# A change to a kernel

A Trainium2 kernel in raw Bass. Each change is traced through the code before it is run; then its result is given, and at the end why.

## The inputs

From the reference program:

~~~python
D_MODEL = 2048
BATCH = 1
SEQ = 256
DEPTH = 1
CHUNK = 64
EPS = 1e-6
A_HEADS = 8
A_DK = 128
A_DV = 128
A_CONV = 4
A_QK = A_HEADS * A_DK
A_V = A_HEADS * A_DV
B_HEADS = 4
B_DK = 128
B_DV = 256
B_GATE_RANK = 16
B_GATE_NORM = 16.0
B_QK = B_HEADS * B_DK
B_V = B_HEADS * B_DV
N_GROUPS = 4
EXP_PER_GROUP = 8
N_EXPERTS = N_GROUPS * EXP_PER_GROUP
TOPK_IN_GROUP = 2
D_FF_EXPERT = 512
ROW_BLOCK = 128
IN_SPLITS = (A_QK, A_QK, A_V, A_V, A_HEADS, A_HEADS,
             B_QK, B_QK, B_V, B_V, B_GATE_RANK, D_MODEL, D_MODEL)
IN_COLS = 2 * A_QK + 2 * A_V + 2 * A_HEADS + 2 * B_QK + 2 * B_V + B_GATE_RANK + 2 * D_MODEL
kernel_name = "hybrid_gdn_gla_hiermoe_block"
_drawn_inputs = setup_inputs
def setup_inputs(seed: int = 0) -> dict:
    key = jax.random.key(seed)
    ks = jax.random.split(key, 24)
    L, D = DEPTH, D_MODEL
    nrm = jax.random.normal
    dt = jnp.exp(jax.random.uniform(ks[4], (L, A_HEADS)) * (jnp.log(0.1) - jnp.log(0.001)) + jnp.log(0.001))
    return {
        "x": nrm(ks[0], (BATCH, SEQ, D), jnp.float32),
        "norm_mix": 1.0 + 0.01 * nrm(ks[1], (L, D)),
        "w_in": nrm(ks[2], (L, D, IN_COLS)) * D ** -0.5,
        "conv_a": nrm(ks[3], (L, A_CONV, 2 * A_QK + A_V)) * A_CONV ** -0.5,
        "a_log": jnp.log(jax.random.uniform(ks[5], (L, A_HEADS), minval=1.0, maxval=16.0)),
        "dt_bias": dt + jnp.log(-jnp.expm1(-dt)),
        "a_norm": 1.0 + 0.01 * nrm(ks[6], (L, A_DV)),
        "w_gk2": nrm(ks[7], (L, B_GATE_RANK, B_QK)) * B_GATE_RANK ** -0.5,
        "b_gk": 0.1 * nrm(ks[8], (L, B_QK)),
        "b_norm": 1.0 + 0.01 * nrm(ks[9], (L, B_DV)),
        "w_oa": nrm(ks[10], (L, A_V, D)) * A_V ** -0.5,
        "w_ob": nrm(ks[11], (L, B_V, D)) * B_V ** -0.5,
        "w_out": nrm(ks[12], (L, D, D)) * D ** -0.5,
        "norm_ffn": 1.0 + 0.01 * nrm(ks[13], (L, D)),
        "w_rg": nrm(ks[14], (L, D, N_GROUPS)) * D ** -0.5,
        "b_rg": 0.01 * nrm(ks[15], (L, N_GROUPS)),
        "w_re": nrm(ks[16], (L, D, N_GROUPS, EXP_PER_GROUP)) * D ** -0.5,
        "b_re": 0.01 * nrm(ks[17], (L, N_GROUPS, EXP_PER_GROUP)),
        "w1": nrm(ks[18], (L, N_EXPERTS, D, D_FF_EXPERT)) * D ** -0.5,
        "w3": nrm(ks[19], (L, N_EXPERTS, D, D_FF_EXPERT)) * D ** -0.5,
        "w2": nrm(ks[20], (L, N_EXPERTS, D_FF_EXPERT, D)) * D_FF_EXPERT ** -0.5,
        "norm_final": 1.0 + 0.01 * nrm(ks[21], (D,)),
    }
def setup_inputs(seed=0):
    import zlib
    import numpy as np
    out = dict(_drawn_inputs(seed))
    spreads = {}
    factors = {'norm_mix': 3.005,
     'a_norm': 8.0,
     'b_norm': 4.419,
     'norm_ffn': 3.853,
     'b_rg': 64.0,
     'b_re': 39.336,
     'norm_final': 30.522}
    for name, (base, spread) in spreads.items():
        noise = np.random.default_rng([zlib.crc32(name.encode()), seed]).standard_normal(out[name].shape)
        drawn = base * np.exp(spread * noise) if base else spread * noise
        out[name] = __import__('jax').numpy.asarray(drawn.astype(out[name].dtype))
    for name, factor in factors.items():
        out[name] = (out[name] * factor).astype(out[name].dtype)
    return out
~~~

## The kernel

This version passes the check below. Parts that the changes do not touch are left out, as marked.

~~~python
from contextlib import ExitStack
import concourse.bass as bass
from concourse import mybir
F32 = mybir.dt.float32
F32R = mybir.dt.float32r
I32 = mybir.dt.int32
ALU = mybir.AluOpType
ACT = mybir.ActivationFunctionType
AX = mybir.AxisListType
P = 128
D = 2048
SEQ = 256
NM = SEQ // P
KT = D // P
CB = 512
NC = D // CB
HT = KT // 2
SLOT = HT * CB
CT = 4
CHUNK = CT * CB
HALF = D // 2
BCH = KT // CT
EPS = 1e-6
A_HEADS, A_D, TAPS = 8, 128, 4
B_HEADS, B_DK, B_DV, RANK = 4, 128, 256, 16
GATE_NORM = 16.0
GH = 4
NG = A_HEADS // GH
GU = GH * NM
QSCALE = float(A_D) ** -0.5
AQ = A_HEADS * A_D
BQK, BV = B_HEADS * B_DK, B_HEADS * B_DV
C_AQ, C_AK, C_AV, C_AZ = 0, AQ, 2 * AQ, 3 * AQ
C_BETA = 4 * AQ
C_BQ = C_BETA + 2 * A_HEADS
C_BK = C_BQ + BQK
C_BV = C_BK + BQK
C_BG = C_BV + BV
C_LR = C_BG + BV
C_MA = C_LR + RANK
C_MB = C_MA + D
NSM = 2 * A_HEADS + RANK
LEVELS = [1 << i for i in range(7)]
GROUPS, EPG = 4, 8
NE = GROUPS * EPG
FF = 512
FT = FF // P
CAP = 64
PAIRS = NE // 2
NEG = -3.0e38
SMALL = 16 * 12
PRE = 2
BLOCKS = ([("gla", i, C_BQ + CB * i) for i in (2, 3, 0, 1, 4, 5)]
          + [("gdn0", i, c) for i, c in enumerate((C_AQ, C_AK, C_AV, C_AZ))]
          + [("gdn1", i, c + CB) for i, c in enumerate((C_AQ, C_AK, C_AV))]
          + [("gateB", i, C_MB + CB * i) for i in range(PRE)]
          + [("gdn1", 3, C_AZ + CB)]
          + [("gateA", i, C_MA + CB * i) for i in range(NC)])
def by_channel(b):
    which, i, _ = BLOCKS[b]
    return (which == "gla" and i < 2) or (which in ("gdn0", "gdn1") and i < 3)
def evicted(b):
    same = sum(by_channel(c) == by_channel(b) for c in range(b + 1))
    return ("zT" if by_channel(b) else "z"), same
Z_BLOCKS = sum(not by_channel(b) for b in range(len(BLOCKS)))
RING_A = 4
NSPLIT = 3
RAW_M = 3
RING_M = 8
MS = 2 * CT * CB
# ... lines 71 to 76 stand in the diff
             + [f"{w}{b}" for b in LEVELS[1:] for w in ("Tt", "Y", "dU") if b > 2 or w != "Tt"]
             + ["u0", "wT", "S", "v1", "oi", "o", "oaT"])
STEPS = GLA_STEPS + [f"{s}.{g}" for g in range(NG) for s in GDN_STEPS]
FIRST_BLOCKS = 2
SPAN_BLOCKS = [7, 4 + PRE, 1 + NC]
SPANS = [
    {"small": 1, "smallT": 0, "cw": 1, "blrT": 2, "gc": 1, "gkT": 6, "lv_eye": 2, "lv1": 2, "lv2": 1,
     "lv4": 2, "lv8": 1, "lv16": 2, "lv32": 1, "lv64": 2, "kd": 1, "bo1": 3},
] + [
    {f"{k}.0": v for k, v in
     {"gcb": 9, "ssq": 2, "vtok": 1, "khT": 1, "PT": 1, "dU2": 1, "dU4": 1, "dU8": 1, "dU16": 1, "dU32": 1,
      "dU64": 1, "Y1": 1, "o": 3}.items()},
    {f"{k}.1": v for k, v in
     {"gcb": 8, "ssq": 1, "vtok": 1, "khT": 1, "PT": 0, "dU2": 1, "dU4": 1, "dU8": 1, "dU16": 1, "dU32": 1,
      "dU64": 1, "Y1": 1, "o": 2}.items()},
]
def fillers():
    out = {s: [] for s in STEPS}
    q = FIRST_BLOCKS * BCH
    for span, blocks in zip(SPANS, SPAN_BLOCKS):
        assert sum(span.values()) == blocks * BCH, span
        for s in STEPS:
            n = span.get(s, 0)
            out[s] = out[s] + list(range(q, q + n))
            q += n
    assert q == len(BLOCKS) * BCH
    return out
FILL = fillers()
def build(nc, x, norm_mix, w_in, conv_a, a_log, dt_bias, a_norm, w_gk2, b_gk, b_norm, w_oa, w_ob, w_out,
          norm_ffn, w_rg, b_rg, w_re, b_re, w1, w3, w2, norm_final, y):
    x_v = x[0].rearrange("(m p) d -> p m d", p=P)
    y_v = y[0].rearrange("(m p) d -> p m d", p=P)
    win_v = w_in[0].rearrange("(p k) n -> p k n", k=KT)
    wout_v = w_out[0].rearrange("(k p) n -> p k n", p=P)
    woa_v = w_oa[0].rearrange("(k p) n -> p k n", p=P)
    wob_v = w_ob[0].rearrange("(k p) n -> p k n", p=P)
    w1_v = w1[0].rearrange("e (p k) f -> e p (k f)", k=KT)
    w3_v = w3[0].rearrange("e (p k) f -> e p (k f)", k=KT)
    w2_v = w2[0].rearrange("e (p t) n -> e p (t n)", t=FT)
    w2_h = w2[0].rearrange("e (p t) n -> e p t n", t=FT)
    with ExitStack() as ctx:
        semaphores = {}
        def sem(name):
            if name not in semaphores:
                semaphores[name] = ctx.enter_context(nc.semaphore(name))
            return semaphores[name]
        FREE = 53200
        ARENA = nc.sbuf_base + (-nc.sbuf_base) % 32
        arena = ctx.enter_context(nc.sbuf_tensor("arena", [P, FREE], F32))
        rounds_i = ctx.enter_context(nc.sbuf_tensor("rounds_i", [P, 2], I32))
        def cut(at, size):
            return arena[:, at:at + size], at + size
        def split_tensor(name, at, size):
            t = nc.alloc_sbuf_tensor_at(name, [P, size], F32R, offset=ARENA + 4 * at)
            return t[:, :]
        H0 = 0
        hTh = split_tensor("hT_hi", H0, KT * SEQ).rearrange("p (k t) -> p k t", k=KT)
        H1 = H0 + KT * SEQ
        hTl = split_tensor("hT_lo", H1, KT * SEQ).rearrange("p (k t) -> p k t", k=KT)
        OAB = H1 + KT * SEQ
        oaT_f, at = cut(OAB, A_HEADS * SEQ)
        obT_f, at = cut(at, A_HEADS * SEQ)
        oaT = oaT_f.rearrange("p (k t) -> p k t", k=A_HEADS)
        obT = obT_f.rearrange("p (k t) -> p k t", k=A_HEADS)
        RM = at
        MIX = 6 * NM * CB + 12840 + 4 * NM * CB
        RA = RM + MIX
        ringA, at = cut(RA, RING_A * CHUNK)
        ringA = ringA.rearrange("p (s n) -> p s n", s=RING_A)
        w_hi, w_lo = [], []
        SPLIT0 = RA + RAW_M * CHUNK
        for i in range(RING_A):
            w_lo.append(split_tensor(f"w_lo{i}", RA + i * CHUNK, CHUNK))
        for i in range(NSPLIT):
            w_hi.append(split_tensor(f"w_hi{i}", at, CHUNK))
# ... lines 152 to 158 stand in the diff
        ident, at = cut(at, P)
        upT, at = cut(at, P)
        ones, at = cut(at, P)
        iota, at = cut(at, CAP)
        identc, at = cut(at, P // 2)
        MASKS = at
        mask = {}
        for b in LEVELS:
            mask[b], at = cut(at, P)
        wsm, at = cut(at, KT * (GROUPS + NE))
        cw, at = cut(at, 3 * A_HEADS * TAPS)
        zs, at = cut(at, NM * NSM)
        nmix, at = cut(at, KT)
        nffn, at = cut(at, KT)
        anorm, at = cut(at, 1)
        bnorm, at = cut(at, 2)
        bgk, at = cut(at, B_HEADS)
        alog, at = cut(at, A_HEADS)
        dtb, at = cut(at, A_HEADS)
        half16 = NM * A_HEADS
        beta, at = cut(at, half16)
        gdec, at = cut(at, half16)
        xa, at = cut(at, half16)
        na, at = cut(at, half16)
        gcol, at = cut(at, half16)
        gdif, at = cut(at, half16)
        eg, at = cut(at, half16)
        ekd, at = cut(at, half16)
        bhalf, at = cut(at, half16)
        beg, at = cut(at, half16)
        ss1, at = cut(at, NM)
        rstd, at = cut(at, NM)
        rstdh, at = cut(at, NM)
        ssqk, at = cut(at, 16)
        rqk, at = cut(at, 16)
        rms, at = cut(at, 16)
        rmf, at = cut(at, 16)
        pw, at = cut(at, 16)
        ss2, at = cut(at, NM)
        rstd2, at = cut(at, NM)
        nfft, at = cut(at, KT)
        ssp, at = cut(at, NM * NC)
        bias, at = cut(at, GROUPS + NE)
        rbc, at = cut(at, SEQ)
        rbcq, at = cut(at, SEQ)
        rdiag, at = cut(at, NM * P)
        brg, bre = bias[:, 0:GROUPS], bias[:, GROUPS:GROUPS + NE]
        assert at <= FREE, at
        zs3 = zs.rearrange("p (m c) -> p m c", m=NM)
        def mh(t):
            return t.rearrange("p (m h) -> p m h", m=NM)
        at = RM
        Z1_AT = at
        Z1, at = cut(at, 6 * NM * CB)
        TEMPS = at
        LAST = RM + MIX - 4 * NM * CB
        Z0, _ = cut(LAST, 4 * NM * CB)
        xs0 = Z0.rearrange("p (m d) -> p m d", m=NM)
        gateA = xs0
        names = {}
        def temps(base, sizes):
            at = base
            for n, s in sizes:
                names[n], at = cut(at, s)
# ... lines 223 to 231 left out
        convw = arena[0:TAPS, TEMPS:TEMPS + 3 * AQ]
# ... lines 233 to 242 left out
        at = RM + EARLY_SLOTS * MS
# ... lines 244 to 247 left out
        sqs, at = cut(at, CB)
        assert at <= RA, (at, RA)
        h2, _ = cut(H1, NM * D)
        h2 = h2.rearrange("p (m k c) -> p m k c", m=NM, k=KT)
        at = SPLIT0
        xeT, at = cut(at, KT * P)
        xeT = xeT.rearrange("p (k s) -> p k s", k=KT)
# ... lines 255 to 259 left out
        aT, at = cut(at, FT * P)
        hid, at = cut(at, FF)
# ... lines 262 to 265 left out
        sel, at = cut(at, NM * P)
        pos, at = cut(at, NM * NE)
        Wt, at = cut(at, NM * NE)
        Mt, at = cut(at, NM * NE)
        assert at <= consts, (at, consts)
        selg, at = cut(RM + (EARLY_SLOTS + 2) * MS, NM * P)
        assert at <= SPLIT0, (at, SPLIT0)
        nfin, junk = ringM[0][:, 0:D], ringM[1]
        xn = ringM[2][:, 0:NM * HALF].rearrange("p (m n) -> p m n", m=NM)
        at = MASKS
# ... lines 276 to 285 left out
        small_w = [split_tensor(f"small_{n}", TEMPS + 9216 + KT * NSM * i, KT * NSM) for i, n in enumerate(("hi", "lo"))]
        o_hi = [split_tensor(f"o{b}_hi", TEMPS + 4096 * i, 2048) for i, b in enumerate("ab")]
        o_lo = [split_tensor(f"o{b}_lo", TEMPS + 4096 * i + 2048, 2048) for i, b in enumerate("ab")]
        MRG = TEMPS + 8192
        tb = arena[:, MRG:MRG + NM * CB].rearrange("p (m n) -> p m n", m=NM)
        tyb = arena[:, MRG + 1024:MRG + 2048].rearrange("p (m n) -> p m n", m=NM)
# ... lines 292 to 296 left out
        def drained(step):
            base, _, g = step.partition(".")
# ... lines 299 to 314 left out
        def wait(eng, what):
            eng.wait_ge(sem(what[0]), what[1])
# ... lines 317 to 329 left out
        block = ctx.enter_context(nc.Block())
        CH_MIX = BCH * len(BLOCKS)
        MERGE, at_chunk = [], CH_MIX
        for c in list(range(PRE, NC)) + list(range(PRE)):
            a_at = at_chunk + (BCH if c >= PRE else 0)
            b_at = a_at + A_HEADS // CT
            at_chunk = b_at + A_HEADS // CT
            MERGE.append((c, a_at, b_at, at_chunk))
        CH_MERGE = at_chunk
        CHUNKS = CH_MERGE + BCH * NC
        def chunks_before(i):
            return FIRST_BLOCKS * BCH + sum(len(FILL[s]) for s in STEPS[:i])
        class Splitter:
            def __init__(self, split, evacuate, lag=0):
                self.x, self.blocks, self.split, self.evacuate, self.lag = 0, 0, split, evacuate, lag
            def follow(self, end):
                while self.x < end:
                    if self.x + NSPLIT < CHUNKS:
                        self.split(self.x + NSPLIT)
                    self.x += 1
                    self.evacuate_to(self.x - self.lag)
            def evacuate_to(self, end):
                while self.blocks < min(end, CH_MIX) // BCH:
                    self.evacuate(self.blocks)
                    self.blocks += 1
            def before(self, step, most=CHUNKS):
                i = STEPS.index(step)
                end, last = chunks_before(i), chunks_before(i - 1) if i else 0
                self.seen = end
                self.follow(min(end - min(1, end - last), self.x + most))
                if most == CHUNKS:
                    self.evacuate_to(end)
            def rest(self):
                self.follow(self.seen)
        @block.sync
        def _(sp):
            sp.dma_start(xs0[:, 0, :], x_v[:, 0, :]).then_inc(sem("x_in0"), 16)
            sp.dma_start(nmix, norm_mix[0].rearrange("(p k) -> p k", k=KT)).then_inc(sem("nmix_in"), 16)
            sp.dma_start(xs0[:, 1, :], x_v[:, 1, :]).then_inc(sem("x_in1"), 16)
            def load(x, src):
                if x >= RING_A:
                    sp.wait_ge(sem("chunk"), x - RING_A + 1)
                sp.dma_start(ringA[:, x % RING_A, :].rearrange("p (k n) -> p k n", k=CT), src)\
                    .then_inc(sem(f"raw{x % RING_A}"), 16)
            _, _, c = BLOCKS[0]
            for h, name in enumerate(("part_in", "raw0")):
                sp.dma_start(ringA[:, 0, h * 2 * CB:(h + 1) * 2 * CB].rearrange("p (k n) -> p k n", k=2),
                             win_v[:, 2 * h:2 * h + 2, c:c + CB]).then_inc(sem(name), 16)
            x = 1
            for b, (_, _, c) in enumerate(BLOCKS):
                for h in range(1 if b == 0 else 0, BCH):
                    load(x, win_v[:, h * CT:(h + 1) * CT, c:c + CB])
                    x += 1
            for c, *_ in MERGE:
                if c >= PRE:
                    for h in range(BCH):
                        load(x, win_v[:, h * CT:(h + 1) * CT, C_MB + c * CB:C_MB + (c + 1) * CB])
                        x += 1
                for v in (woa_v, wob_v):
                    for h in range(A_HEADS // CT):
                        load(x, v[:, h * CT:(h + 1) * CT, c * CB:(c + 1) * CB])
                        x += 1
            for c in range(NC):
                if c == 1:
# ... lines 394 to 426 stand in the diff
            end = more_rounds * (PAIRS // UNROLL) + (PAIRS // UNROLL - 1)
            with sp.Fori(1, end) as i:
                with sp.Fori(i & (PAIRS // UNROLL - 1), (i & (PAIRS // UNROLL - 1)) + 1) as p:
                    for u in range(UNROLL):
                        load_pair(p * UNROLL + u, i * UNROLL, u, 0, PER_PAIR)
            load_pair(PAIRS - 2, more_rounds * PAIRS + (PAIRS - 2), 0, 0, PER_PAIR)
            load_pair(PAIRS - 1, more_rounds * PAIRS + (PAIRS - 2), 1, 0, RING_M - 2)
            def last_slot(j, piece):
                slot = (PER_PAIR + j) % RING_M
                if piece == 0:
                    sp.wait_ge(sem("slotM_free"),
                               more_rounds * (PAIRS * PER_PAIR) + ((PAIRS - 1) * PER_PAIR + j + 1))
                return ringM[slot], f"slotM{slot // 2}"
            for piece in range(2):
                for e in range(2):
                    slot, name = last_slot(RING_M - 2 + e, piece)
                    sp.dma_start(slot[:, piece * D:(piece + 1) * D],
                                 w3_v[2 * (PAIRS - 1) + e, :, (2 + piece) * D:(3 + piece) * D])\
                        .then_inc(sem("part_in" if piece else name), 16)
            for half in range(2):
                for piece, (t0, t1) in enumerate(((0, 2), (2, 4)) if half == 0 else ((0, 2), (2, 3), (3, 4))):
                    for e in range(2):
                        slot, name = last_slot(RING_M + 2 * half + e, piece)
                        sp.dma_start(slot[:, t0 * HALF:t1 * HALF].rearrange("p (t n) -> p t n", t=t1 - t0),
                                     w2_h[2 * (PAIRS - 1) + e, :, t0:t1, half * HALF:(half + 1) * HALF])\
                            .then_inc(sem(f"w2_tail{half + piece - 1}" if piece else name), 16)
            sp.wait_ge(sem("slotM_free"), more_rounds * (PAIRS * PER_PAIR) + (PAIRS * PER_PAIR + RING_M - 4))
            sp.dma_start(nfin, norm_final.partition_broadcast(P)).then_inc(sem("nfin_in"), 16)
            for m in range(NM):
                for h, name in enumerate(("y_lo", "y_hi")):
                    wait(sp, (name, m + 1))
                    sp.dma_start(y_v[:, m, h * HALF:(h + 1) * HALF], x1[:, m, h * HALF:(h + 1) * HALF])\
                        .then_inc(sem("y_out"), 16)
            sp.wait_ge(sem("y_out"), 32 * NM)
        @block.gpsimd
        def _(pool):
            links = [0]
            def link(ins):
                links[0] += 1
                ins.then_inc(sem("pool_link"), 1)
                pool.wait_ge(sem("pool_link"), links[0])
            nc.gpsimd.memset(ident, 0.0)
            nc.gpsimd.memset(ones, 1.0)
            nc.gpsimd.memset(pw, -0.5)
            link(nc.gpsimd.memset(upT, 1.0))
            nc.gpsimd.affine_select(out=ident, in_=ident, compare_op=ALU.not_equal, fill=1.0, base=0,
                                    pattern=[[-1, P]], channel_multiplier=1).then_inc(sem("ident"), 1)
            link(nc.gpsimd.affine_select(out=upT, in_=upT, compare_op=ALU.is_ge, fill=0.0, base=0,
                                         pattern=[[1, P]], channel_multiplier=-1))
            def masks(upper):
                for b in LEVELS:
                    i = nc.gpsimd.memset(mask[b], 1.0)
                link(i)
                for part in range(2):
                    for b in LEVELS:
                        mb = P // (2 * b)
                        if upper:
                            base, st = ((-1000, [[-2 * b, mb], [1000, 2], [0, b]]) if part == 0
                                        else (b - 1, [[2 * b, mb], [0, 2], [0, b]]))
                        else:
                            base, st = ((-b, [[-2 * b, mb], [-1000, 2], [0, b]]) if part == 0
                                        else (2 * b - 1, [[2 * b, mb], [0, 2], [0, b]]))
                        v = mask[b].rearrange("p (m s r) -> p m s r", s=2, r=b)
# ... lines 490 to 502 left out
            w3d = wsm[:, 0:KT * NSM].rearrange("p (k c) -> p k c", k=KT)
# ... lines 504 to 512 left out
            small(nffn, norm_ffn[0].rearrange("(p k) -> p k", k=KT), "small_in")
# ... lines 514 to 516 left out
            link(nc.gpsimd.tensor_scalar(ss1, ss1, 1.0 / D, EPS, ALU.mult, ALU.add))
# ... lines 518 to 531 left out
            for g in range(NG):
# ... lines 533 to 556 left out
                for i, b in list(enumerate(LEVELS))[1:-1]:
# ... lines 558 to 572 left out
            wr = wsm.rearrange("p (k c) -> p k c", k=KT)
            small(wr[:, :, 0:GROUPS], w_rg[0].rearrange("(k p) g -> p k g", k=KT), "wr_in")
            small(wr[:, :, GROUPS:GROUPS + NE], w_re[0].rearrange("(k p) g e -> p k (g e)", k=KT), "wr_in")
            small(nfft, norm_ffn[0].rearrange("(k p) -> p k", k=KT), "wr_in")
            pool.wait_ge(sem("wr_in"), 48)
            nc.gpsimd.tensor_tensor(wr, wr, nfft.unsqueeze(2).to_broadcast([P, KT, GROUPS + NE]), ALU.mult)\
                .then_inc(sem("wr"), 1)
            wait(pool, ("ss2", 1))
            link(nc.gpsimd.tensor_scalar(ss2, ss2, 1.0 / D, EPS, ALU.mult, ALU.add))
# ... lines 582 to 623 left out
        def _(act):
            def high(x):
                act.wait_ge(sem(f"raw{x % RING_A}"), 16 * (x // RING_A + 1))
                if x >= NSPLIT:
                    act.wait_ge(sem("chunk"), x - NSPLIT + 1)
                nc.scalar.activation(w_hi[x % NSPLIT], ringA[:, x % RING_A, :], ACT.Copy).then_inc(sem("w_hi"), 1)
            def evac(b):
                if by_channel(b):
                    return
                which, i, _ = BLOCKS[b]
                act.wait_ge(sem("chunk"), BCH * (b + 1))
# ... lines 635 to 658 left out
            act.wait_ge(sem("nmix_in"), 16)
            high_tokens(0)
            act.wait_ge(sem("part_in"), 16)
# ... lines 662 to 672 left out
            for m in range(NM):
                nc.scalar.activation(Z1[:, m * D:(m + 1) * D], xs0[:, m, :], ACT.Square,
# ... lines 675 to 678 left out
            nc.scalar.activation(small_w[0], wsm[:, 0:KT * NSM], ACT.Copy).then_inc(sem("small_split"), 1)
# ... lines 680 to 709 left out
            for i, b in enumerate(LEVELS):
# ... lines 711 to 735 left out
            for g in range(NG):
# ... lines 737 to 766 left out
                for i, b in enumerate(LEVELS[1:]):
# ... lines 768 to 794 left out
            for i, o in enumerate((oaT_f, obT_f)):
                nc.scalar.activation(o_hi[i], o, ACT.Copy).then_inc(sem("o_hi"), 1)
            def high_columns(j):
                c = MERGE[j][0]
# ... lines 799 to 801 left out
            for j, (c, a_at, b_at, end) in enumerate(MERGE):
                if c >= PRE:
                    sp_.follow(a_at)
                    act.wait_ge(sem("chunk"), a_at)
# ... lines 806 to 815 left out
            for c in range(NC):
                sp_.follow(min(CH_MERGE + BCH * (c + 1) + 1, CHUNKS))
# ... lines 818 to 834 left out
            def h2_piece(b):
                for m in range(NM):
                    nc.scalar.activation(h2[:, m, 4 * b:4 * b + 4, :],
                                         x1[:, m, :].rearrange("p (c k) -> p k c", k=KT)[:, 4 * b:4 * b + 4, :],
# ... lines 839 to 854 left out
            def gate_and_transpose(n):
                act.wait_ge(sem("slotM_free"), n * PER_PAIR + RING_M + 4)
# ... lines 857 to 859 left out
            def expert_pair(n, u):
                gate_and_transpose(n)
                weights_out(n + 1, 1 - u)
                for k in range(NC):
                    if k < NC - 1:
                        act.wait_ge(sem("down"), n * (NC - 1) + k + 1)
                    else:
                        act.wait_ge(sem("slotM_free"), n * PER_PAIR + (RING_M + PER_PAIR))
# ... lines 868 to 876 left out
            def squares(k, m):
                act.wait_ge(sem("xadd"), last * 8 + (8 + 2 * k + m + 1))
                nc.scalar.activation(junk[:, (2 * k + m) * CB:(2 * k + m + 1) * CB], x1[:, m, k * CB:(k + 1) * CB],
                                     ACT.Square, scale=float(D) ** -0.5,
                                     accum_out=ssq4[:, m, k:k + 1]).then_inc(sem("ss3"), 1)
            def evict(k):
                if k % 2 == 0:
                    act.wait_ge(sem("down"), last * (NC - 1) + k // 2 + 1)
                else:
                    act.wait_ge(sem("slotM_free"), last * PER_PAIR + (RING_M + 8 + 2 * (k // 2 + 1)))
# ... lines 887 to 904 left out
        def _(dve):
# ... lines 906 to 926 left out
            dve.wait_ge(sem("nmix_in"), 16)
# ... lines 928 to 935 left out
            def evac(b):
                if not by_channel(b):
                    return
                which, i, _ = BLOCKS[b]
                dve.wait_ge(sem("chunk"), BCH * (b + 1))
# ... lines 941 to 959 left out
            tt(small_w[1], wsm[:, 0:KT * NSM], small_w[0].bitcast(F32), ALU.subtract).then_inc(sem("small_split"), 1)
# ... lines 961 to 1025 left out
            for i, b in enumerate(LEVELS):
# ... lines 1027 to 1086 left out
            for g in range(NG):
# ... lines 1088 to 1146 left out
                for i, b in enumerate(LEVELS[1:]):
# ... lines 1148 to 1190 left out
            for i, o in enumerate((oaT_f, obT_f)):
                dve.wait_ge(sem("o_hi"), i + 1)
                tt(o_lo[i], o, o_hi[i].bitcast(F32), ALU.subtract).then_inc(sem("o_lo"), 1)
            def low_columns(j):
                c = MERGE[j][0]
                dve.wait_ge(sem("mTh"), j + 1)
                stt(hTl[:, CT * c:CT * (c + 1), :].rearrange("p k t -> p (k t)"), psum[:, 6 * CB:8 * CB], 0.5,
                    hTh[:, CT * c:CT * (c + 1), :].rearrange("p k t -> p (k t)").bitcast(F32), ALU.mult,
                    ALU.subtract).then_inc(sem("mT"), 1)
            for j, (c, a_at, b_at, end) in enumerate(MERGE):
# ... lines 1201 to 1204 left out
                dve.wait_ge(sem("chunk"), b_at)
# ... lines 1206 to 1209 left out
                dve.wait_ge(sem("chunk"), end)
# ... lines 1211 to 1226 left out
            for c in range(NC):
                cs = slice(c * CB, (c + 1) * CB)
                sp_.follow(CH_MERGE + BCH * (c + 1))
                for m in range(NM):
                    if c == NC - 1 and m == 0:
                        wait(dve, ("first_part", 1))
                    else:
                        dve.wait_ge(sem("chunk"), CH_MERGE + BCH * (c + 1))
# ... lines 1235 to 1332 left out
            def expert_pair(n, u, more):
# ... lines 1334 to 1336 left out
                dve.wait_ge(sem("slotM_free"), n * PER_PAIR + 2 * RING_M)
# ... lines 1338 to 1376 left out
            for m in range(NM):
                wait(dve, ("pool_end", 2 * NM + m + 1))
                stt(x1[:, m, HALF:D], x1[:, m, HALF:D], rstd2[:, m:m + 1], nfin[:, HALF:D], ALU.mult, ALU.mult)\
                    .then_inc(sem("y_hi"), 1)
        @block.tensor
        def _(pe):
# ... lines 1383 to 1389 left out
            def chunk(x, m_banks, lhs, k0, start, stop, rows0=False):
# ... lines 1391 to 1401 left out
                i.then_inc(sem("chunk"), 1)
            def chunk_by_channel(x, b, h):
# ... lines 1404 to 1406 left out
                for k in range(CT):
                    for head in range(GH):
                        o = banks[:, head * SEQ:(head + 1) * SEQ]
                        cs = slice(k * CB + head * P, k * CB + (head + 1) * P)
                        first = h == 0 and k == 0 and head % 2 == 0
                        last = h == BCH - 1 and k == CT - 1 and head % 2 == 1
                        mm(o, wh[:, cs], hTh[:, h * CT + k, :], start=first, stop=False)
                        mm(o, wh[:, cs], hTl[:, h * CT + k, :], start=False, stop=False)
                        i = mm(o, wl[:, cs], hTh[:, h * CT + k, :], start=False, stop=last)
                i.then_inc(sem("chunk"), 1)
            def project(x):
# ... lines 1418 to 1422 left out
                chunk(x, (bank(2 * (b % 2)), bank(2 * (b % 2) + 1)), (hTh, hTl), h * CT, h == 0, h == BCH - 1)
# ... lines 1424 to 1426 left out
            def keep_running(times):
                for _ in range(times):
# ... lines 1429 to 1431 left out
            for m in range(NM):
                pe.wait_ge(sem(f"x_in{m}"), 16)
                for i in range(8):
                    for k in range(2):
                        j = tr(bank(i)[:, (k * NM + m) * P:(k * NM + m + 1) * P], xs0[:, m, 2 * i + k::KT], ident)
# ... lines 1437 to 1449 left out
            i.then_inc(sem("chunk"), 1)
# ... lines 1451 to 1458 left out
            sh, sl_ = [t.rearrange("p (k c) -> p k c", k=KT) for t in small_w]
            for k in range(KT):
# ... lines 1461 to 1463 left out
                i = mm(o, sh[:, k, :], hTl[:, k, :], start=False, stop=(k == KT - 1))
# ... lines 1465 to 1508 left out
            for j, b in enumerate(LEVELS):
# ... lines 1510 to 1565 left out
            for g in range(NG):
# ... lines 1567 to 1605 left out
                for j, b in enumerate(LEVELS[1:]):
# ... lines 1607 to 1679 left out
            def transpose_merged(j):
                c = MERGE[j][0]
                pe.wait_ge(sem("merged"), j + 1)
                if j:
                    pe.wait_ge(sem("mT"), j)
# ... lines 1685 to 1689 left out
            for j, (c, *_) in enumerate(MERGE):
                if c >= PRE:
                    if j:
                        pe.wait_ge(sem("tb"), j)
                    for h in range(BCH):
                        chunk(x, (bank(0), bank(1)), (hTh, hTl), h * CT, h == 0, h == BCH - 1)
                        x += 1
                for w, got in enumerate(("gya", "gyb")):
# ... lines 1698 to 1701 left out
                    for h in range(A_HEADS // CT):
                        chunk(x, (bank(2 + 2 * w), bank(3 + 2 * w)), (oh[w], ol[w]), h * CT, h == 0,
# ... lines 1704 to 1708 left out
            wr = wsm.rearrange("p (k c) -> p k c", k=KT)
            def transpose_x1(c):
                if c:
                    wait(pe, ("x1T", c))
                else:
                    wait(pe, ("gyb", NC))
                if c == NC - 1:
                    for m in range(NM):
                        pe.wait_ge(sem("x1"), 2 * c + m + 1)
                        for k in range(CT):
                            i = tr(bank(4 + m)[:, k * P:(k + 1) * P],
                                   x1[:, m, (CT * c + k) * P:(CT * c + k + 1) * P], ident)
                        i.then_inc(sem("x1Tp"), 1)
                    return
                pe.wait_ge(sem("x1"), 2 * (c + 1))
                for k in range(CT):
                    for m in range(NM):
                        i = tr(bank(4 + k // 2)[:, ((k % 2) * NM + m) * P:((k % 2) * NM + m + 1) * P],
                               x1[:, m, (CT * c + k) * P:(CT * c + k + 1) * P], ident)
                i.then_inc(sem("x1Tp"), 1)
            def route(c):
                wait(pe, ("wr", 1))
                wait(pe, ("x1T", c + 1))
                for m in range(NM):
                    if c == NC - 1:
                        wait(pe, ("x1T", c + m + 1))
                    for k in range(CT):
                        i = mm(bank(6 + m, R), x1c[c % 2][:, k, m * P:(m + 1) * P],
                               wr[:, CT * c + k, :], start=(c == 0 and k == 0), stop=(c == NC - 1 and k == CT - 1))
                i.then_inc(sem("logits"), 1)
            for c in range(NC):
                if c >= 2:
                    pe.wait_ge(sem("x1"), 2 * (c - 1))
                elif c == 1:
                    pe.wait_ge(sem("gya"), NC)
                else:
                    pe.wait_ge(sem("tb"), NC - PRE)
                for h, (k_block, *_) in enumerate(MERGE):
                    if c == 0:
                        if h == 2:
                            transpose_merged(NC - 1)
                        pe.wait_ge(sem("mT"), h + 1)
                    chunk(x, (bank(2 * (c % 2)), bank(2 * (c % 2) + 1)), (hTh, hTl), k_block * CT, h == 0,
                          h == BCH - 1, rows0=(x == CHUNKS - 1))
                    x += 1
                    if c and h == 1:
                        transpose_x1(c - 1)
                    if c and h == 2:
                        route(c - 1)
            assert x == CHUNKS
            transpose_x1(NC - 1)
            route(NC - 1)
            keep_running(14)
            wait(pe, ("M0", 1))
            mm(bank(5)[:, 0:2], upT, rt["M0"][:, 0:2], start=True, stop=True)
            mm(bank(5)[:, 2:4], upT, rt["M0"][:, 2:4], start=True, stop=False)
            mm(bank(5)[:, 2:4], ones, rt["M0"][:, 0:2], start=False, stop=True).then_inc(sem("ranks0"), 1)
            keep_running(6)
            def ranks():
                wait(pe, ("Mt", 1))
                mm(bank(1)[:, 0:NE], upT, Mt[:, 0:NE], start=True, stop=True)
                mm(bank(1)[:, NE:2 * NE], upT, Mt[:, NE:2 * NE], start=True, stop=False)
                mm(bank(1)[:, NE:2 * NE], ones, Mt[:, 0:NE], start=False, stop=True).then_inc(sem("ranks"), 1)
# ... lines 1772 to 1777 stand in the diff
            def gather(n, b, first=False):
                if first:
                    pe.wait_ge(sem("h2"), 2 * (b + 1))
                if not first or b >= 2:
                    pe.wait_ge(sem("xe"), n * 4 + (b - 1))
                for k in range(4):
                    for m in range(NM):
                        i = mm(bank(2 + b % 2)[:, k * P:(k + 1) * P], h2[:, m, 4 * b + k, :],
                               sel[:, m * P:(m + 1) * P], start=(m == 0), stop=(m == NM - 1))
                i.then_inc(sem("gath"), 1)
            def weights_in(n):
                if isinstance(n, int) and n == 0:
                    wait(pe, ("first_sel", 2))
                else:
                    pe.wait_ge(sem("selg"), n)
                for m in range(NM):
                    tr(bank(1)[:, m * P:(m + 1) * P], sel[:, m * P:(m + 1) * P], ident)
                for m in range(NM):
                    i = mm(bank(1)[:, SEQ:SEQ + 1], selg[:, m * P:(m + 1) * P], ones[:, 0:1], start=(m == 0),
                           stop=(m == NM - 1))
                i.then_inc(sem("combT"), 1)
            def last_down(n, u, arrived):
                def combine(k):
                    pe.wait_ge(sem("ylo"), n * NC + (k + 1))
                    for m in range(NM):
                        j = 2 * k + m
                        if j >= 4:
                            pe.wait_ge(sem("xadd"), n * 8 + (j + 5))
                        ms = slice(m * P, (m + 1) * P)
                        mm(bank(j % 4), comb[u][:, ms], y_hi[k], start=True, stop=False)
                        mm(bank(j % 4), comb[u][:, ms], y_lo[k], start=False, stop=True).then_inc(sem("cmb"), 1)
                for piece in range(4):
                    half, tp = divmod(piece, 2)
                    if tp:
                        wait(pe, (f"w2_tail{half}", 32))
                    else:
                        src = arrived(8 + 2 * half)
                    for t in range(2):
                        if piece == 3 and t:
                            wait(pe, ("w2_tail2", 32))
                        for k in range(2):
                            for e in range(2):
                                i = mm(bank(4 + 2 * half + k)[e * CAP:(e + 1) * CAP, :],
                                       aT[:, (2 * tp + t) * P + e * CAP:(2 * tp + t) * P + (e + 1) * CAP],
                                       src[e][:, tp * D + t * HALF + k * CB:tp * D + t * HALF + (k + 1) * CB],
                                       start=(tp == 0 and t == 0), stop=(tp == 1 and t == 1))
                            if tp == 1 and t == 1 and k == 0:
                                i.then_inc(sem("down"), 1)
                    if tp:
                        i.then_inc(sem("slotM_free"), 2)
                    if piece:
                        combine(piece - 1)
                combine(NC - 1)
# ... lines 1831 to 1836 stand in the diff
                    pe.wait_ge(sem("xe"), n * 4 + 4)
                for w in range(2):
                    if w:
                        if first:
                            weights_in(n)
                        pe.wait_ge(sem("comb"), n + 1)
                    for q in range(4):
                        if first and w == 0:
                            pe.wait_ge(sem("xe"), q + 1)
                            if q == 1:
                                ranks()
                            if q in (1, 2):
                                gather(n, q + 1, first=True)
# ... lines 1850 to 1856 stand in the diff
                                    rows = src[q % 2][:, (e * CT + k % CT) * CB:(e * CT + k % CT + 1) * CB]
                                else:
                                    rows = src[e][:, (k % 8) * CB:(k % 8 + 1) * CB]
                                i = mm(bank(w)[e * CAP:(e + 1) * CAP, :], xeT[:, k, e * CAP:(e + 1) * CAP], rows,
                                       start=(k == 0), stop=(k == KT - 1))
                        if first:
                            i.then_inc(sem("slotM_free"), 1)
                        elif q % 2:
                            i.then_inc(sem("slotM_free"), 2)
                if more:
                    pe.wait_ge(sem("sel"), n + 1)
                    gather(n + 1, 0)
                pe.wait_ge(sem("hid"), n + 1)
                for t in range(FT):
                    i = tr(bank(0)[:, t * P:(t + 1) * P], hid[:, t::FT], ident)
                i.then_inc(sem("actT"), 1)
                if more:
                    weights_in(n + 1)
                    gather(n + 1, 1)
                pe.wait_ge(sem("aT"), n + 1)
                pe.wait_ge(sem("xadd"), n * 8 + 8)
                if not more:
                    return last_down(n, u, arrived)
                for t in range(FT):
                    if t % 2 == 0:
                        src = arrived(8 + t)
                    for k in range(NC):
                        for e in range(2):
                            i = mm(bank(4 + k)[e * CAP:(e + 1) * CAP, :],
                                   aT[:, t * P + e * CAP:t * P + (e + 1) * CAP],
                                   src[e][:, (t % 2) * D + k * CB:(t % 2) * D + (k + 1) * CB],
                                   start=(t == 0), stop=(t == FT - 1))
                        if t == FT - 1 and k < NC - 1:
                            i.then_inc(sem("down"), 1)
                    if t % 2:
                        i.then_inc(sem("slotM_free"), 2)
                for k in range(NC):
                    if k % 2 == 0:
                        gather(n + 1, 2 + k // 2)
                    if k < 2:
                        pe.wait_ge(sem("ylo"), n * NC + 2 * (k + 1))
                    for m in range(NM):
                        if k >= 2:
                            pe.wait_ge(sem("xadd"), n * 8 + (8 + 2 * (k - 2) + m + 1))
                        ms = slice(m * P, (m + 1) * P)
                        mm(bank(4 + 2 * (k % 2) + m), comb[u][:, ms], y_hi[k], start=True, stop=False)
                        mm(bank(4 + 2 * (k % 2) + m), comb[u][:, ms], y_lo[k], start=False, stop=True)\
                            .then_inc(sem("cmb"), 1)
            wait(pe, ("first_sel", 1))
            for b in range(2):
                gather(0, b, first=True)
            expert_pair(0, 0, 0, True, first=True)
            wait(pe, ("rounds_ready", 1))
            more_rounds = pe.value_load(rounds_i[0:1, 1:2], min_val=0, max_val=SEQ // CAP - 1)
            expert_pair(1, 0, 1, True)
            end = more_rounds * (PAIRS // UNROLL) + (PAIRS // UNROLL - 1)
            with pe.Fori(1, end) as i:
                for u in range(UNROLL):
                    expert_pair(i * UNROLL + u, i, u, True)
            expert_pair(more_rounds * PAIRS + (PAIRS - 2), end, 0, True)
            expert_pair(more_rounds * PAIRS + (PAIRS - 1), end, 1, False)
_INS = ["x", "norm_mix", "w_in", "conv_a", "a_log", "dt_bias", "a_norm", "w_gk2", "b_gk", "b_norm", "w_oa", "w_ob",
        "w_out", "norm_ffn", "w_rg", "b_rg", "w_re", "b_re", "w1", "w3", "w2", "norm_final"]
def kernel(**inputs):
# ... lines 1921 to 1930 left out
    args.append(nc.dram_tensor("out_y", (1, SEQ, D), _mybir.dt.float32, kind="ExternalOutput").ap())
# ... lines 1932 to 1934 left out
~~~

## The check

Each version is built for the chip and then run in the instruction-level simulator with its race detector on. The run must end, and the outputs must be finite and agree with the reference within bounds. A version can fail by a data race, a semaphore race, a deadlock, NaN or inf, wrong values, a read of memory that it has not written, or a refusal by the build. The simulator fills memory that was never written with NaN and refuses most reads of bytes that still belong to an earlier tile. The race detector takes semaphore waits and drains, with what follows from them, as order. Queue order serves between TensorE's matmuls and transposes, except in the row-tile case below; on another engine it does not order a compute instruction's write after an earlier compute instruction's read, whatever the distance. It also counts as data races, when nothing orders them, two engines on one PSUM bank and 32-partition quadrant, reads included; two matmuls from different row tiles of one tiling mode into one bank and quadrant; and two Pool instructions in which different Q7 cores both read or both write the same 16 partitions, the cores being counted from each operand's start partition. A wait on an engine's compute instruction covers its earlier compute instructions. Most reads of SBUF or PSUM bytes last written under another tensor's name are refused, padding included.

## Change 1, to the kernel above

~~~diff
--- before.py
+++ after.py
@@ -71,6 +71,7 @@
 PER_PAIR = 12
 UNROLL = 2
 EARLY_SLOTS = 5
+FIRST_IN = (("x_in1", 64), ("x_in0", 48), ("nmix_in", 48), ("part_in", 48))
 GLA_STEPS = (["rbc", "small", "cw", "smallT", "blrT", "gc", "gkT", "lv_eye"]
              + [f"lv{b}" for b in LEVELS] + ["kd", "bS", "bo0", "bo1", "obT0", "obT1"])
 GDN_STEPS = (["gcb", "ssq", "ktok", "vtok", "khT", "A", "PT", "Y1"]
@@ -152,7 +153,8 @@
             at += CHUNK
         slot_at = [RM + MS * i for i in range(EARLY_SLOTS)] + [RM + MS * (EARLY_SLOTS + 1), H0, RM + MS * EARLY_SLOTS]
         assert RA <= RM + MS * (EARLY_SLOTS + 1)
-        ringM = [arena[:, a:a + MS] for a in slot_at]
+        ringM = [arena[:, a:a + MS] for a in slot_at[-1:] + slot_at[:-1]]
+        first_in = [arena[:, a:a + MS] for a in slot_at[:-1] + [SPLIT0 + KT * P]]
         consts = at
         x1 = arena[:, OAB:OAB + NM * D].rearrange("p (m d) -> p m d", m=NM)
         at = consts
@@ -394,33 +396,42 @@
                     wait(sp, ("o_lo", 2))
                     for m in range(NM):
                         sp.dma_start(x1[:, m, :], x_v[:, m, :]).then_inc(sem("x_back"), 16)
-                for h, *_ in MERGE:
+                for at, (h, *_) in enumerate(MERGE):
                     load(x, wout_v[:, h * CT:(h + 1) * CT, c * CB:(c + 1) * CB])
                     x += 1
+                    if c == 2 and at % 2:
+                        e = at // 2
+                        wait(sp, ("mT", NC))
+                        sp.dma_start(first_in[0][:, e * D:(e + 1) * D], w1_v[e, :, 0:D])\
+                            .then_inc(sem("x_in1"), 16)
             assert x == CHUNKS
-            def load_pair(pair, n, u, lo, hi):
+            def load_pair(pair, n, u, lo, hi, shifted=False):
                 for j in range(lo, hi):
                     part, e = divmod(j, 2)
                     v, q = ((w1_v, w3_v, w2_v)[part // 2], part % 2)
                     slot = (PER_PAIR * u + j) % RING_M
-                    sp.wait_ge(sem("slotM_free"), n * PER_PAIR + (PER_PAIR * u + j + 1))
+                    if not shifted:
+                        sp.wait_ge(sem("slotM_free"), n * PER_PAIR + (PER_PAIR * u + j + 1))
+                    elif PER_PAIR * u + j > RING_M:
+                        sp.wait_ge(sem("slotM_free"), PER_PAIR * u + j)
                     sp.dma_start(ringM[slot], v[bass.ds(pair * 2 + e, 1), :, q * MS:(q + 1) * MS]
                                  .rearrange("a p n -> (a p) n")).then_inc(sem(f"slotM{slot // 2}"), 16)
             def load_quarters(lo, hi):
                 for j in range(lo, hi):
                     v, q = (w1_v, w3_v)[j // 4], j % 4
-                    sp.dma_start(ringM[j].rearrange("p (e n) -> p e n", e=2),
+                    sp.dma_start(first_in[j].rearrange("p (e n) -> p e n", e=2),
                                  v[0:2, :, q * D:(q + 1) * D].rearrange("e p n -> p e n"))\
-                        .then_inc(sem(f"slotM{j // 2}"), 16)
-            wait(sp, ("mT", NC))
-            load_quarters(0, EARLY_SLOTS)
+                        .then_inc(sem(FIRST_IN[j // 2][0]), 16)
+            load_quarters(1, EARLY_SLOTS)
+            wait(sp, ("chunk", CHUNKS - 1))
+            load_quarters(EARLY_SLOTS, EARLY_SLOTS + 1)
             wait(sp, ("chunk", CHUNKS))
-            load_quarters(EARLY_SLOTS, RING_M - 1)
+            load_quarters(EARLY_SLOTS + 1, RING_M)
             wait(sp, ("ss2", 1))
             wait(sp, ("logits", NC))
-            load_quarters(RING_M - 1, RING_M)
-            load_pair(0, 0, 0, RING_M, PER_PAIR)
-            load_pair(1, 0, 1, 0, PER_PAIR)
+            load_pair(0, 0, 0, RING_M, PER_PAIR, shifted=True)
+            load_pair(1, 0, 1, 0, 2 * RING_M - PER_PAIR, shifted=True)
+            load_pair(1, 0, 1, 2 * RING_M - PER_PAIR, PER_PAIR)
             wait(sp, ("rounds_ready", 1))
             rounds = sp.value_load(rounds_i[0:1, 0:1], min_val=1, max_val=SEQ // CAP)
             more_rounds = sp.value_load(rounds_i[0:1, 1:2], min_val=0, max_val=SEQ // CAP - 1)
@@ -1772,6 +1783,8 @@
                 mm(bank(4, NE), ones, Mt[:, 0:NE], start=True, stop=False)
                 mm(bank(4, NE), ones, Mt[:, NE:2 * NE], start=False, stop=True).then_inc(sem("ranks"), 1)
             pe.sem_inc(sem("slotM_free"), RING_M)
+            for i in range(RING_M // 2):
+                pe.sem_inc(sem(f"slotM{i}"), 32)
             pe.sem_inc(sem("gath"), 4)
             pe.sem_inc(sem("combT"), 1)
             pe.sem_inc(sem("xadd"), 8)
@@ -1831,6 +1844,9 @@
             def expert_pair(n, it, u, more, first=False):
                 def arrived(j):
                     at = PER_PAIR * u + j
+                    if first and j < RING_M:
+                        wait(pe, FIRST_IN[j // 2])
+                        return first_in[j:j + 2]
                     pe.wait_ge(sem(f"slotM{at % RING_M // 2}"), it * 96 + 32 * (at // RING_M + 1))
                     return [ringM[at % RING_M + e] for e in range(2)]
                 if not first:
@@ -1850,7 +1866,7 @@
                         if q % 2 == 0:
                             src = arrived(4 * w + q)
                         elif w and q == 3 and not more:
-                            wait(pe, ("part_in", 48))
+                            wait(pe, ("part_in", 80))
                         for k in range(CT * q, CT * q + CT):
                             for e in range(2):
                                 if first:
~~~

### Trace

1. Hunks in order.
- `FIRST_IN` names four (semaphore, value) pairs.
- `ringM` is rotated, and `first_in` becomes a second list of eight blocks.
- SP brings in `first_in[0]` by two DMAs during c == 2, then quarters 1..7 on the reused semaphores. `load_pair` gains `shifted`.
- PE adds 32 to each of `slotM0..3`.
- `arrived` uses `FIRST_IN` and `first_in` for the first pair's j < 8.
- The last `part_in` wait goes from 48 to 80.

2. Addresses in words. `H1`=4096, `OAB`=8192, `RM`=12288, MIX=6144+12840+4096=23080, `RA`=35368, `SPLIT0`=41512. `w_hi` spans 43560..49704, and `consts`=49704. `slot_at` = 12288, 16384, 20480, 24576, 28672, 36864, 0, 32768. New `ringM` = 32768, 12288, 16384, 20480, 24576, 28672, 36864, 0. `first_in` = 12288, 16384, 20480, 24576, 28672, 36864, 0, 43560. The last block ends at 47656, below `consts`.

3. Early DMA into 12288..16384. `wait(sp, ("mT", NC))` stands before it. Merge chunks: 20 blocks*4=80, then 8+8+4+4, so CH_MERGE=104 and CHUNKS=120. At c == 2, at == 1, SP has just issued load 113, which waited for chunk >= 110. Chunk 107 itself needed mT >= 4, so the wait is already satisfied and cannot deadlock. The block lies in Z1 (12288..18432). The passing code filled slots 0..4 behind the same mT wait, but at a later place. Is anything there read between? `x1` is at 8192..12288, `x1[:, m, :]` comes back from DRAM, `sqs` is above 32768, and the printed projection reads hTh, hTl and the rings. The hidden merge lines must have finished with the gates to produce mT = 4. The source `w1_v[e, :, 0:D]` is [128, 2048] and matches the `e` half of quarter 0.

4. Semaphore totals.
- `x_in1`: 16 + 2*16 + quarter 1's 16 = 64.
- `x_in0`: 16 + quarters 2, 3 = 48.
- `nmix_in`: 16 + quarters 4, 5 = 48.
- `part_in`: 16 + quarters 6, 7 = 48, then two tail DMAs = 80.

Each wait needs the full sum, so no partial engine count can satisfy it; the Trainium skill's DMA page warns that an intermediate value proves nothing about which bytes landed. The printed early waits for 16 by PE, ACT and DVE precede mT = 4, behind which SP issues every new increment.

5. Quarter 5 goes to 36864..40960, which overlies ringA slots 0, 1 and 2 (35368..41512). `wait(sp, ("chunk", CHUNKS - 1))` gives 119, so chunks 0..118 are consumed. The remaining chunk 119 has slot 119%4=3 at 41512..43560 and `w_hi[2]` at 47656. Neither meets quarter 5. Had it used slot 0, 1 or 2, this wait would have been one too low; it does not.

6. Quarters 6 and 7 wait for chunk 120. H0 holds hTh, whose last printed read is chunk 119. Block 43560..47656 is `w_hi[0]` and `w_hi[1]`, last used by chunks 117 and 118. Both are free.

7. Does quarter 7 meet later buffers? `xeT` is 41512..43560, ending exactly where the block starts. Lines 255 to 259 are left out. `y_hi[k]` and `y_lo[k]` with k < 4 would take 8*512=4096 words and end at 47656. Then aT 512, hid 512, 512 for two `comb` of 256, sel 256 and 192 more give 49640 <= 49704, which agrees with the assertion. On that layout only y_hi/y_lo share the block. ACT writes `y_hi`, and DVE `y_lo` behind it, after `down` or `slotM_free` of the pair's down projections, and PE increments those after w == 1, q == 3. The last write of hid stands behind DVE's `n * PER_PAIR + 2 * RING_M` = 16, when all eight quarters are read. Where ACT's gate result lies is not printed.

8. Names: quarter 7 is written through `arena` and read through `arena`, so the older `w_hi` name does not matter. y_hi/y_lo are written again before they are read.

9. Shifted reuse, with slotM_free starting at 8 and rising by one per quarter.
- at 8: no wait, `ringM[0]`=32768. The region up to 35368 holds `sqs` and hidden names; the `ss2` and `logits` NC waits stand before it, as they did for the same physical block earlier.
- at 9: wait 9, 12288 = `first_in[0]`, read at q 0.
- at 10: wait 10, 16384 = `first_in[1]`. at 11: wait 11, 20480 = `first_in[2]`.
- at 12: wait 12, 24576 = `first_in[3]`. at 13: wait 13, 28672 = `first_in[4]`.
- at 14: wait 14, 36864 = `first_in[5]`. at 15: wait 15, 0 = `first_in[6]`.
- at 16, unshifted: wait 12+4+1=17, `ringM[0]`, released by pair 0's first w2 step (16 to 18).

Every value names exactly the block being overwritten. Each increment sits on the quarter's last matmul, and matmuls complete in order.

10. `slotM0..3`. The first eight loads no longer add 32 to each, so PE adds it. Pair 0's w2: at 8 waits slotM0 >= 64 = 32 + 2*16. at 10 does the same on slotM1. Pair 1: at 12 waits slotM2 >= 32*2=64, and at 14 waits slotM3 >= 64. The next DMA on slotM0 (at 16) waits slotM_free 17, which comes after that wait, so 64 can be met by one set of increments only. For it=1, u=0: 96+32=128 on slotM0. Increments so far: 32, then at 8, 9 (64), 16, 17 (96), 24, 25 (128). This holds.

11. Is a PE increment on a DMA semaphore allowed? The skill's DMA rules say a DMA semaphore should be dedicated and 0 at its first DMA use. Here PE's +32 and SP's first DMA on slotM0 are unordered. Additions commute, no wait below 64 exists on these in the printed code, and PE's increment precedes its own waits. Whether a check of the builder or simulator objects is not shown; by the count the value is right and remains a multiple of 16.

12. Deadlock: all eight quarters are issued before at 9's wait on slotM_free. PE's first pair needs only those and the routing, and its w2 loads at 9..11 need only quarters 0..2. No cycle appears.

13. The tail: `nfin`, `junk` and `xn` use logical slots 0, 1 and 2. The last pair's w2 pieces sit in slots 4..7. The nfin wait, PAIRS*12+4, means every w1/w3 piece is released. The rotation keeps blocks disjoint, so these uses move together. `selg` at 40960..41216 touches neither 36864..40960 nor `SPLIT0`.

14. Python names: `at` inside the sync function is a new local and `arrived` has its own. `wait(pe, FIRST_IN[j // 2])` receives a pair, and `first_in[j:j + 2]` serves both `src[q % 2]` positions.

15. No fault follows from the printed lines. The riskiest new access is quarter 7 in the old `w_hi` space: the wait on chunk 120 closes its start, and slotM_free 16 closes its end for the down results. The remaining doubts are the hidden buffers there and the mixed increments on `slotM0..3`. The forecast is a pass.

Verdict before the run: it passes the check (chance of passing: 80 in 100).

### Result

The version passed the check. It also gave the right result on a Trainium2 chip.

## Why change 1 passed

A near version failed with a semaphore race:

~~~text
SemaphoreRace: PE (I-8320) waits for semaphore $112 slotM0 >= 32, which can be met by SP (I-324) (incremented it to 32) and also by SP (I-335) (incremented it to 48): on hardware the wait may pass after either.
~~~

From that version to this one:

~~~diff
--- before.py
+++ after.py
@@ -72,4 +72,5 @@
 UNROLL = 2
 EARLY_SLOTS = 5
+FIRST_IN = (("x_in1", 64), ("x_in0", 48), ("nmix_in", 48), ("part_in", 48))
 GLA_STEPS = (["rbc", "small", "cw", "smallT", "blrT", "gc", "gkT", "lv_eye"]
              + [f"lv{b}" for b in LEVELS] + ["kd", "bS", "bo0", "bo1", "obT0", "obT1"])
@@ -403,5 +404,5 @@
                         wait(sp, ("mT", NC))
                         sp.dma_start(first_in[0][:, e * D:(e + 1) * D], w1_v[e, :, 0:D])\
-                            .then_inc(sem("slotM0" if e else "x_in1"), 16)
+                            .then_inc(sem("x_in1"), 16)
             assert x == CHUNKS
             def load_pair(pair, n, u, lo, hi, shifted=False):
@@ -421,5 +422,5 @@
                     sp.dma_start(first_in[j].rearrange("p (e n) -> p e n", e=2),
                                  v[0:2, :, q * D:(q + 1) * D].rearrange("e p n -> p e n"))\
-                        .then_inc(sem(f"slotM{j // 2}"), 16)
+                        .then_inc(sem(FIRST_IN[j // 2][0]), 16)
             load_quarters(1, EARLY_SLOTS)
             wait(sp, ("chunk", CHUNKS - 1))
@@ -1783,4 +1784,6 @@
                 mm(bank(4, NE), ones, Mt[:, NE:2 * NE], start=False, stop=True).then_inc(sem("ranks"), 1)
             pe.sem_inc(sem("slotM_free"), RING_M)
+            for i in range(RING_M // 2):
+                pe.sem_inc(sem(f"slotM{i}"), 32)
             pe.sem_inc(sem("gath"), 4)
             pe.sem_inc(sem("combT"), 1)
@@ -1842,6 +1845,9 @@
                 def arrived(j):
                     at = PER_PAIR * u + j
+                    if first and j < RING_M:
+                        wait(pe, FIRST_IN[j // 2])
+                        return first_in[j:j + 2]
                     pe.wait_ge(sem(f"slotM{at % RING_M // 2}"), it * 96 + 32 * (at // RING_M + 1))
-                    return [(first_in if first and j < RING_M else ringM)[at % RING_M + e] for e in range(2)]
+                    return [ringM[at % RING_M + e] for e in range(2)]
                 if not first:
                     pe.wait_ge(sem("xe"), n * 4 + 4)
@@ -1858,10 +1864,8 @@
                             if q in (1, 2):
                                 gather(n, q + 1, first=True)
-                        if first and w == 0 and q == 0:
-                            wait(pe, ("x_in1", 32))
                         if q % 2 == 0:
                             src = arrived(4 * w + q)
                         elif w and q == 3 and not more:
-                            wait(pe, ("part_in", 48))
+                            wait(pe, ("part_in", 80))
                         for k in range(CT * q, CT * q + CT):
                             for e in range(2):
~~~

The easiest break is the first wait on each arrival semaphore. With `shifted=True`, the load at 8 has no `slotM_free` wait, so nothing from the first pair's reads holds it back. In the near version `slotM0` took 16 from half of quarter 0 and 16 from quarter 1. The load at 8 could bring it to 48 while PE still waited for 32. The message names exactly these values. I-324 is likely quarter 1 and I-335 likely the load at 8.

The Trainium skill's DMA page gives the hardware reason: engines finish independently, so a later DMA's early +1s can fill the count of one that has not fully landed.

This version puts the first eight quarters on `FIRST_IN`. Its totals are 64, 48, 48 and 48. Only `part_in` rises again, to 80, and those tail DMAs come behind late `slotM_free` waits.

`pe.sem_inc(sem(f"slotM{i}"), 32)` replaces the missing 32 on each ring semaphore. PE's lowest ring wait is therefore 64, which needs its own 32 and both new DMAs. The next `slotM0` load, at 16, waits for `slotM_free` 17, which PE reaches only after that wait. Reuse is closed by `sp.wait_ge(sem("slotM_free"), PER_PAIR * u + j)`: the load at 9 waits for 9, that is, for quarter 0 to have been read.

The trace in hindsight. The forecast was right. Steps 4 and 10 decided it: each `FIRST_IN` wait asks for the full sum, and each ring wait of 64 can be met by one set of increments only. Step 9 closes block reuse. 

Step 7 assumes the layout of the left-out lines 255 to 259, and step 3 leaves the hidden merge lines open. The check found no fault in either place. Step 11's doubt about PE and DMA increments on one semaphore is settled for the check. The skill page asks for 0 at the first DMA use, which is not assured here; the chip run gave the right result all the same.

To carry over. When a prefetch loses its slot-free wait because it goes to a different block, check whether its completion shares a semaphore with loads still being awaited. If arrivals move to other semaphores, recount every later wait on both the old and the new ones.
